# A change to a kernel

A Trainium2 kernel in Tile. Each change is traced through the code before it is run; then its result is given, and at the end why.

## The inputs

From the reference program:

~~~python
D_MODEL = 1024
BATCH = 1
SEQ = 1024
DEPTH = 2
N_MIXERS = 2
NORM_EPS = 1e-5
DILATED_GROUPS = ((128, 1), (512, 4), (2048, 16))
N_GROUPS = len(DILATED_GROUPS)
ATTN_HEADS = 8
HEAD_DIM = D_MODEL // ATTN_HEADS
ATTN_WIDTH = ATTN_HEADS * HEAD_DIM
ATTN_IN = N_GROUPS * 3 * ATTN_WIDTH
ATTN_BLOCK = 128
ROPE_THETA = 10000.0
GLA_HEADS = 4
GLA_KEY_DIM = D_MODEL // 2
GLA_VAL_DIM = D_MODEL
GLA_DK = GLA_KEY_DIM // GLA_HEADS
GLA_DV = GLA_VAL_DIM // GLA_HEADS
GLA_GATE_RANK = 16
GLA_GATE_NORMALIZER = 16.0
GLA_CHUNK = 64
GLA_IN = 2 * GLA_KEY_DIM + 2 * GLA_VAL_DIM + GLA_GATE_RANK
D_FF = 4 * D_MODEL
kernel_name = "hybrid_dilated_attn_gla_sqrelu"
_drawn_inputs = setup_inputs
def setup_inputs(seed: int = 0) -> dict:
    key = jax.random.key(seed)
    ks = jax.random.split(key, 16)
    n_attn = (DEPTH + 1) // N_MIXERS
    n_gla = DEPTH // N_MIXERS
    def w(k, shape, fan_in):
        return jax.random.normal(k, shape, jnp.float32) * (fan_in ** -0.5)
    def gain(k, shape):
        return 1.0 + 0.02 * jax.random.normal(k, shape, jnp.float32)
    return {
        "x": jax.random.normal(ks[0], (BATCH, SEQ, D_MODEL), jnp.float32),
        "norm_mix_w": gain(ks[1], (DEPTH, D_MODEL)),
        "norm_mlp_w": gain(ks[2], (DEPTH, D_MODEL)),
        "final_norm_w": gain(ks[3], (D_MODEL,)),
        "attn_w_in": w(ks[4], (n_attn, D_MODEL, ATTN_IN), D_MODEL),
        "attn_w_out": w(ks[5], (n_attn, ATTN_WIDTH, D_MODEL), ATTN_WIDTH),
        "gla_w_in": w(ks[6], (n_gla, D_MODEL, GLA_IN), D_MODEL),
        "gla_w_gate_up": w(ks[7], (n_gla, GLA_GATE_RANK, GLA_KEY_DIM), GLA_GATE_RANK),
        "gla_b_gate": 0.02 * jax.random.normal(ks[8], (n_gla, GLA_KEY_DIM), jnp.float32),
        "gla_norm_w": gain(ks[9], (n_gla, GLA_DV)),
        "gla_w_out": w(ks[10], (n_gla, GLA_VAL_DIM, D_MODEL), GLA_VAL_DIM),
        "mlp_w_up": w(ks[11], (DEPTH, D_MODEL, D_FF), D_MODEL),
        "mlp_w_down": w(ks[12], (DEPTH, D_FF, D_MODEL), D_FF),
    }
def setup_inputs(seed=0):
    import zlib
    import numpy as np
    out = dict(_drawn_inputs(seed))
    spreads = {}
    factors = {'norm_mix_w': 2.924,
     'final_norm_w': 9.054,
     'gla_b_gate': 8.0,
     'gla_norm_w': 20.291,
     'norm_mlp_w': 2.728}
    for name, (base, spread) in spreads.items():
        noise = np.random.default_rng([zlib.crc32(name.encode()), seed]).standard_normal(out[name].shape)
        drawn = base * np.exp(spread * noise) if base else spread * noise
        out[name] = __import__('jax').numpy.asarray(drawn.astype(out[name].dtype))
    for name, factor in factors.items():
        out[name] = (out[name] * factor).astype(out[name].dtype)
    return out
~~~

## The kernel

This version passes the check below. Parts that the changes do not touch are left out, as marked.

~~~python
import math
from collections import deque
from contextlib import ExitStack
import concourse.bass as bass
import concourse.tile as tile
from concourse import mybir
from concourse._compat import with_exitstack
F32 = mybir.dt.float32
F32R = mybir.dt.float32r
BF16 = mybir.dt.bfloat16
U32 = mybir.dt.uint32
U16 = mybir.dt.uint16
# ... lines 13 to 17 left out
P = 128
# ... lines 19 to 22 left out
HEADS = 8
HD = 128
AW = HEADS * HD
NG = 3
# ... lines 27 to 37 left out
def hybrid_trunk(ctx, tc, x, norm_mix, norm_mlp, norm_fin, a_in, a_out, g_in, g_up, g_b, g_nw,
                 g_out, m_up, m_down, tab, msk, gmask, ident_d, out):
    nc = tc.nc
    pe, act, dve, pool, sp = nc.tensor, nc.scalar, nc.vector, nc.gpsimd, nc.sync
    cst = ctx.enter_context(tc.tile_pool(name="cst", bufs=1))
    wk = ctx.enter_context(tc.tile_pool(name="wk", bufs=1))
    psp = ctx.enter_context(tc.tile_pool(name="psp", bufs=8, space=PSUM))
    drp = ctx.enter_context(tc.tile_pool(name="drp", bufs=1, space=DRAM))
    ctx.enter_context(tc.manual_schedule())
    def h8(shape, dt, name):
        return wk.tile(shape, dt, name=name, tag="h8", bufs=12)
    def k4(shape, dt, name):
        return wk.tile(shape, dt, name=name, tag="k4", bufs=25)
    def t2(shape, dt, name):
        return wk.tile(shape, dt, name=name, tag="t2", bufs=8)
    def r6(shape, name):
        return wk.tile(shape, F32, name=name, tag="r6", bufs=1)
    def sm(shape, name):
        return wk.tile(shape, F32, name=name, tag="sm", bufs=19)
# ... lines 57 to 101 left out
        def add(self, src, by=None):
# ... lines 103 to 156 left out
    def add_rows(w, k0, by=None):
# ... lines 158 to 170 left out
        sp.dma_start(t, bass.AP(tensor=row.tensor, offset=row.offset, ap=[[0, P], [1, D]]))
# ... lines 172 to 194 left out
    def row_rstd(rows):
        n = len(rows)
        ss = sm([P, n], "ss")
        for i, r in enumerate(rows):
# ... lines 199 to 201 left out
    def norm_scale(rows, wbc, order=(0, 512), step=512, y=None):
        y = row_rstd(rows) if y is None else y
        xn = [k4([P, D], F32, "xn") for _ in rows]
        for c in order:
            sl = slice(c, c + step)
            for i, r in enumerate(rows):
# ... lines 208 to 215 left out
    def dense_T(w, hT, half, done, more=None, first=None):
# ... lines 217 to 234 left out
        def at(tiles, k):
            n = 4 // len(tiles)
            return tiles[k // n][:, k % n, :]
# ... lines 238 to 244 left out
    wscr = [drp.tile([4 * P * D], U16, name=f"wscr{p}") for p in range(2)]
    class Halves:
        def __init__(self, xs, wbc, up, spill):
            self.xs, self.wbc, self.up, self.spill = xs, wbc, up, spill
            self.xn, self.y = {}, {}
            one = lambda name, dt: [h8([P, 4, 512], dt, name)]
# ... lines 251 to 264 left out
        def send(self, p):
            for i, t in enumerate(self.xn[p]):
                for k in range(2):
                    part = t2([P, D], U16, "half")
                    act.activation(part.rearrange("p (h c) -> p h c", h=2),
                                   t[:, 512 * k:512 * k + 512].bitcast(U16).rearrange("p (c h) -> p h c", h=2), AF.Copy)
                    pool.dma_start(wscr[p].rearrange("(k i p r) -> k i p r", k=2, i=2, p=P)[k, i], part)
        def flip(self, p):
            self.place(p)
            for k in range(2):
                o = self.a[p // 2, k][0].bitcast(U16)[:, :, 512 * (p % 2):512 * (p % 2) + 512]
                sp.dma_start(o, wscr[p][512 * 512 * k:512 * 512 * (k + 1)].rearrange("(r c) -> r c", c=512), transpose=True)
        def turn(self, p, pairs=(0, 2, 1, 3)):
            self.place(p)
            xn = self.xn[p]
            for kp in pairs:
# ... lines 281 to 435 left out
    class Up:
        OPERANDS = ("a11", "a12", "s2", "s1", "s3", "a22", "s4")
        flat = 3
        def __init__(self, i):
            self.w = m_up[i]
            self.count = NP
# ... lines 442 to 457 left out
        def first_stage(self, p):
            w = self.part.setdefault(p, {})
            w["a"] = self.two(F32R, "wah"), self.two(F32R, "wal")
            for k, r in enumerate(self.raw1.pop(p)):
# ... lines 462 to 469 left out
        def stage(self, p, s):
            if p >= self.count:
# ... lines 472 to 481 left out
            elif s == 2:
                if p < self.flat:
                    t = [self.two(F32, "t")]
                else:
                    t = h8([P, 4, 4, 128], F32, "t")
# ... lines 487 to 507 left out
        def product(self, p, s, ks=range(4)):
# ... lines 509 to 519 left out
            for k in ks:
                xh, xl = h.parts(k)
                for n, (u, v) in enumerate(((wh, xh), (wh, xl), (wl, xh))):
# ... lines 523 to 646 left out
    og = [drp.tile([S, NG, HD + 2], F32, name=f"og{h}") for h in range(HEADS)]
    oscr = drp.tile([S, D], F32, name="oscr")
    hscr = [[drp.tile([8 * P * HD], U16, name=f"hscr{h}_{n}") for n in range(2)] for h in range(4)]
    yscr = [[drp.tile([4 * P * DV], U16, name=f"yscr{h}_{p}") for p in range(NB // 2)] for h in range(GH - 1)]
# ... lines 651 to 656 left out
    class Values:
# ... lines 658 to 718 left out
        def product(self, n, blocks=range(4)):
# ... lines 720 to 725 left out
            for k in range(2):
                sh, sl = self.h[ORDER[q]].parts(2 * m + k)
                for t in blocks:
                    c = slice(128 * t, 128 * t + 128)
                    for v, (a, b) in enumerate(((sh, th), (sh, tl), (sl, th))):
# ... lines 731 to 773 left out
    class Mixed(Values):
# ... lines 775 to 782 left out
        def copy(self, name, s, t, g):
# ... lines 784 to 789 left out
            else:
                if t == 0:
                    self.quad[name] = h8([P, 4, 512], F32, "gq")
# ... lines 793 to 824 left out
    def at(t, fn, rank=5):
        agenda.setdefault(t, []).append((rank, fn))
# ... lines 827 to 836 left out
    def load_values(g, h):
        v = k4([P, NB, HD], F32, "v")
        c = slice(HD * h, HD * h + HD)
# ... lines 840 to 848 left out
    scale = HD ** -0.5
    pscr = [drp.tile([2 * P * 512], U16, name=f"pscr{n}") for n in range(8)]
    nscr = [0]
    class Attention:
# ... lines 853 to 863 left out
        def soft(self, j):
# ... lines 865 to 867 left out
            if j % 2 == 0:
                self.row = t2([P, 4, HD + 2], F32, "orow")
            for i in range(2):
                k0, n, m0 = keys_of(self.g, 2 * j + i)
                r = 2 * (j % 2) + i
                m = self.row[:, r, HD + 1:HD + 2]
                dve.tensor_tensor_reduce(pt[:, i, :128 * n], ps[:, i, :128 * n], masks[:, m0:m0 + 128 * n],
                                         -scale, 1e38, op0=OP.add, op1=OP.min, accum_out=m)
                act.activation(pt[:, i, :128 * n], pt[:, i, :128 * n], AF.Exp, scale=-1.0,
                               bias=m, accum_out=self.row[:, r, HD:HD + 1])
# ... lines 878 to 893 left out
        def halves(self, j):
# ... lines 895 to 897 left out
            words = tile_[:, 0, :].bitcast(U16).rearrange("p (i c h) -> p i h c", i=2, h=2)
            parts = tile_[:, 1, :].bitcast(U16)
# ... lines 900 to 905 left out
        def flip(self, j):
            tile_, row = self.st[j]
            scr = self.scr.pop(j)
            out = tile_[:, 0, :].bitcast(U16)
# ... lines 910 to 922 left out
        def values(self, j):
            tile_, row = self.st.pop(j)
            g, h = self.g, self.h
            if j % 2 == 0:
                self.po = bank("pO").rearrange("p (b d) -> p b d", d=HD)
# ... lines 928 to 935 left out
            if j % 2:
                act.activation(row[:, :, 0:HD], po, AF.Copy)
# ... lines 938 to 963 left out
    class Heads(Up):
        SLOTS = (0, 1, 3, 2, 6, 4, 5)
        flat = HEADS * NG
        def __init__(self, h):
            self.h = h
            self.raw, self.raw1, self.part, self.t, self.st = {}, {}, {}, {}, {}
            self.count = HEADS * NG
            self.w = a_in.rearrange("(kt p) (b c) -> p kt b c", p=P, c=AW)
            self.dst = {}
        def load(self, p):
            if p < self.count:
                h, g = divmod(p, NG)
                self.raw[p] = [k4([P, 4, 256], F32, "raw") for _ in range(2)]
                for k in range(2):
                    for b in range(2):
                        sp.dma_start(self.raw[p][k][:, :, 128 * b:128 * b + 128],
                                     self.w[:, 4 * k:4 * k + 4, 3 * g + b, HD * h:HD * h + HD])
        def column(self, p, b, half, bank_, e):
# ... lines 982 to 1002 left out
            at(clock[0] + (3 if p == self.count - 1 and half else 4), turn, 6)
# ... lines 1004 to 1033 left out
        def run_head(self, p):
            self.plan(p)
            if p:
                self.follow(p - 1, 14 * p, self.POINTS if p < self.count - 1 else self.SINGLE)
            for s in self.SLOTS:
                for half in range(2):
                    self.product(p, s, range(2 * half, 2 * half + 2))
                    advance()
        POINTS = (8, 8, 12, 12), (11, 12, 15, 16), (21, 21, 25, 25), (14, 14, 19, 19)
        SINGLE = (8, 10, 12, 14), (12, 14, 16, 18), (14, 16, 18, 20)
        def follow(self, p, c, points):
            h, g = divmod(p, NG)
            a = Attention(g, h, None, None)
            def begin():
                a.qT, a.kT = self.dst.pop((p, 0)), self.dst.pop((p, 1))
            at(c + points[0][0], begin, 0)
            a.plan(c, *points)
    def merge_load(h, half, rows=None, groups=slice(0, NG)):
        if rows is None:
            rows = (h8([P, 4, NG, HD + 2], F32, "rows") if h == HEADS - 1 and half else
                    r6([P, 4, NG, HD + 2], "rows"))
        sp.dma_start(rows[:, :, groups, :], og[h][512 * half:512 * half + 512, groups].rearrange("(t p) g c -> p t g c", p=P))
        return rows
    def merge_weights(rows):
        d = sm([P, 4, NG], "md")
        e = sm([P, 4, NG], "me")
        z = sm([P, 4], "mz")
        dve.tensor_reduce(z, rows[:, :, :, HD + 1], axis=AX.X, op=OP.min)
        dve.tensor_tensor(d, z.unsqueeze(2).to_broadcast([P, 4, NG]), rows[:, :, :, HD + 1], op=OP.subtract)
        act.activation(e, d, AF.Exp)
        return d, e, z
    def merge_shares(rows, d, e, z):
        dve.tensor_tensor(d, e, rows[:, :, :, HD], op=OP.mult)
        dve.tensor_reduce(z, d, axis=AX.X, op=OP.add)
        dve.reciprocal(z, z)
        dve.tensor_tensor(e, e, z.unsqueeze(2).to_broadcast([P, 4, NG]), op=OP.mult)
    def merge_scale(rows, e, t):
        for g in range(NG):
            act.activation(rows[:, t, g, 0:HD], rows[:, t, g, 0:HD], AF.Copy, scale=e[:, t, g:g + 1])
    def merge_join(rows, eng):
        o = t2([P, 4, HD], F32, "om")
        eng.tensor_tensor(o, rows[:, :, 0, 0:HD], rows[:, :, 1, 0:HD], op=OP.add)
        eng.tensor_tensor(o, o, rows[:, :, 2, 0:HD], op=OP.add)
        return o
    def merge(rows, d, e, z):
        merge_shares(rows, d, e, z)
        o12 = rows.rearrange("p t g c -> p (t g) c")[:, :, 0:HD]
        dve.tensor_tensor(o12, o12, e.rearrange("p t g -> p (t g)").unsqueeze(2).to_broadcast([P, NG * 4, HD]),
                          op=OP.mult)
        return merge_join(rows, dve)
    def merges(h, done):
        rows, part = {}, {}
        def load(half):
            rows[half] = merge_load(h, half)
        def start(half):
            part[half] = merge_weights(rows[half])
        def finish(half):
            done(h, half, merge(rows.pop(half), *part.pop(half)))
        return load, start, finish
    oT1 = {}
    def second(n, kp):
        if (n, kp) not in oT1:
            oT1[n, kp] = (k4([P, 2, 512], F32R, "o1h"), k4([P, 2, 512], F32R, "o1l"))
        return oT1[n, kp]
    def t_half1(p, kp, o):
        hi, lo = second(p // 2, kp)
        sl = slice(256 * (p % 2), 256 * (p % 2) + 256)
        transpose_pair(lambda k, i: o[i][:, 128 * k:128 * k + 128], hi[:, :, sl], lo[:, :, sl])
    def t_head(h, half, o):
        kp, k = divmod(h - 4, 2)
        hi, lo = second(half, kp)
        ps = bank("pT")
        for b in range(4):
            pe.transpose(ps[:, 128 * b:128 * b + 128], o[:, b, :], ident)
        split(hi[:, k, :], lo[:, k, :], ps)
    reached = set()
    def merged(h, half, o):
        if h < 4:
            halved(o, hscr[h][half], 4, HD)
        elif h < HEADS - 1:
            sp.dma_start(oscr[512 * half:512 * half + 512, HD * h:HD * h + HD].rearrange("(b p) c -> p b c", p=P), o)
        else:
            def last():
# ... lines 1117 to 1127 stand in the diff
                       y.rearrange("p b c -> p (b c)").bitcast(U16).rearrange("p (b c h) -> p b h c", b=n, h=2), AF.Copy)
        pool.dma_start(scr.rearrange("(b p c) -> p b c", b=n, p=P), part.rearrange("p (b c) -> p b c", b=n))
    def flip_gla(t, h, p):
        sp.dma_start(t.rearrange("p k t -> p (k t)").bitcast(U16).rearrange("p (k r) -> p k r", k=2),
                     yscr[h][p].rearrange("(r c) -> r c", c=DV), transpose=True)
    def ahead_k4(p):
        t = k4([P, 4, 256], F32, "ol")
        for h in range(2):
            flip_gla(t[:, 2 * h:2 * h + 2, :], h, p)
        return t
    def plan_merges(h, c):
        rows, part = {}, {}
        def load(half):
            rows[half] = merge_load(h, half)
        def weigh(half):
            part[half] = merge_weights(rows[half])
        def join(half):
            del part[half]
            merged(h, half, merge_join(rows.pop(half), dve))
        for half in range(2):
            t = c + 14 + 11 * half
            if half == 0:
                at(t - 4, lambda: rows.update({0: merge_load(h, 0, None, slice(0, 2))}))
                at(t, lambda: merge_load(h, 0, rows[0], slice(2, NG)))
            else:
                at(t + (4 if h == HEADS - 2 else 0), lambda: load(1))
            if half and h == HEADS - 2:
                t += 8
            if half and h < HEADS - 2:
                t += 1
            at(t + 4, lambda half=half: weigh(half), 9)
            at(t + 5, lambda half=half: merge_shares(rows[half], *part[half]), 9)
            for n in range(4):
                at(t + 6 + n, lambda half=half, n=n: merge_scale(rows[half], part[half][1], n), 9)
            at(t + (11 if h == HEADS - 2 and not half else 10), lambda half=half: join(half), 9)
    x0 = [h8([P, 2, D], F32, "x0") for _ in range(NB // 2)]
    vals = Values()
    def rows0(b):
        return x0[b // 2][:, b % 2, :]
    def load_rows(*bs):
        for b in bs:
            sp.dma_start(rows0(b), x[0, 128 * b:128 * b + 128, :])
    wbc, row = k4([P, D], F32, "wbc"), k4([P, D], F32, "row")
    ones = t2([P, P], F32, "ones")
    warm = t2([P, 512], BF16, "warm")
    eps = sm([P, 1], "eps")
    pool.memset(warm, 0.0)
    dve.memset(row, 0.0)
    dve.memset(ones, 1.0)
    dve.memset(eps, EPS)
    act.preload_act_table_set("natural_log_exp_and_others")
    for c in (0, 512):
        sp.dma_start(x0[0][:, 0, c:c + 512], x[0, 0:128, c:c + 512])
    sp.dma_start(row[0:1, :], norm_mix[0:1, :])
    sp.dma_start(ident, ident_d)
    raw0 = k4([P, 2, 512], F32, "raw")
    for k in range(2):
        sp.dma_start(raw0[:, k:k + 1, :], cols(a_in, 2 * AW, 512, 4 + k, 1))
    vals.load(1)
    load_rows(1)
    vals.load(2)
    vals.load(3)
    load_rows(2, 3, 4, 5)
    vals.load(14)
    vals.load(15)
    load_rows(6, 7)
    sp.dma_start(masks, msk)
    idle, spread = bank("warm"), {}
    def run_in(n):
        for _ in range(n):
            pe.matmul(idle, warm[:, 0:P], warm, start=True, stop=True)
    def bc(half):
        ps = spread[half] = bank("pw")
        pe.matmul(ps, ones, row[:, 512 * half:512 * half + 512], start=True, stop=True)
    def wc(half):
        act.activation(wbc[:, 512 * half:512 * half + 512], spread[half], AF.Copy)
    hs = Halves(x0, wbc, vals, None)
    for name in ("a12", "a11"):
        vals.h[name] = Split(hs.one(name + "h", F32R), hs.one(name + "l", F32R))
    for half in range(2):
# ... lines 1208 to 1484 left out
    vals.total(5)
    vals.rounded(5)
    vals.remain(5)
    vals.load(6)
    vals.load(7)
    vals.total(6)
    for c in range(2):
        hs.sum2(c)
    hs.cut("s2", 0)
    vals.rounded(6)
    hs.cut("s2", 1)
    vals.remain(6)
    vals.load(8)
    vals.product(4)
    vals.prep(7)
    hs.sum4()
    vals.product(5)
    for c in range(2):
        hs.cut("s4", c)
    vals.load(9)
    for n in range(6, 8):
        vals.sums(n)
        if n == 7:
            for c in range(2):
                hs.cut("s3", c)
        vals.load(n + 4)
        vals.product(n)
        vals.prep(n + 2)
        if n == 6:
            hs.sum3()
        else:
            for c in range(2):
                hs.cut("a22", c)
    vals.load(12)
    plan = [n for n in range(8, vals.STEPS) if n // 14 not in vals.ahead or n % 14 > 1]
    plan += range(vals.STEPS, vals.STEPS + 5)
    for i, n in enumerate(plan[:-5]):
        if n == 12:
            ctab = h8([P, 2, S], F32, "tab")
            sp.dma_start(ctab[:, 0, :], tab[:, 0, :])
            sp.dma_start(ctab[0:64, 1, :], tab[64:128, 1, :])
            sp.dma_start(ctab[64:128, 1, :], tab[0:64, 1, :])
        if n == vals.STEPS - 2:
            heads = Heads(vals.h)
            heads.load(0)
            heads.stage(0, 0)
            heads.stage(0, 1)
        if n == vals.STEPS - 1:
            heads.stage(0, 2)
            heads.stage(0, 3)
        if n % 14 == 2 and n // 14 in vals.ahead:
            for t in range(4):
                vals.add("c21", "B", t, n // 14 - 1)
        vals.sums(n)
        vals.prep(plan[i + 2])
        vals.load(plan[i + 5])
        vals.product(n)
    for t in range(4):
        vals.add("c21", "B", t, NG - 1)
    class Turned:
        def __init__(self, o, src_x):
            self.o, self.n, self.src_x, self.loaded = o, 0, src_x, set()
            self.xs = []
            self.t = ([h8([P, 2, S], F32R, "oTh") for _ in range(2)], [h8([P, 2, S], F32R, "oTl") for _ in range(2)])
        def load_x(self, tb):
            if tb < NB and tb not in self.loaded:
                self.loaded.add(tb)
                while len(self.xs) < 4:
                    self.xs.append(h8([P, 2, D], F32, "xs"))
                sp.dma_start(self.xs[tb // 2][:, tb % 2, :], self.src_x[128 * tb:128 * tb + 128, :])
        def turn(self, p):
            if self.n == p < 4:
                self.n += 1
                t = self.o[p]
                for kp in range(2):
                    hi, lo = (x[kp][:, :, 256 * p:256 * p + 256] for x in self.t)
                    split(hi, lo, t[:, 2 * kp:2 * kp + 2, :])
    ol = []
    turned = Turned(ol, x[0])
    for p in range(heads.count):
        h, g = divmod(p, NG)
        if g == 1 and h:
            plan_merges(h - 1, 14 * p)
        if p == heads.count - 1:
# ... lines 1569 to 1581 stand in the diff
            steps.popleft()()
            now[0] += 1
            run_due()
    def tail():
        c = clock[0]
        heads.follow(heads.count - 1, c, ((8, 8, 9, 10), (10, 11, 12, 13), (12, 13, 14, 15)))
        load, start, finish = merges(HEADS - 1, merged)
        rows = {}
        advance()
        def early(half):
            t = rows[half] = h8([P, 4, 512], F32, "ol2")
            sp.dma_start(t[:, :, 0:384], oscr[512 * half:512 * half + 512, 512:896].rearrange("(b p) c -> p b c", p=P))
        at(c + 4, lambda: early(0))
        at(c + 16, lambda: early(1))
        for i, (half, h) in enumerate(((0, 4), (0, 5), (0, 6), (1, 4), (1, 5), (1, 6))):
            at(c + (13 + 3 * i if half == 0 else 21 + i), lambda half=half, h=h: t_head(h, half, rows[half][:, :, HD * (h - 4):HD * (h - 4) + HD]))
        at(c + 15, lambda: (load(0), load(1)), 9)
        at(c + 18, lambda: start(0))
        at(c + 19, lambda: finish(0))
        at(c + 20, lambda: start(1))
        at(c + 21, lambda: finish(1))
        steps.extend([advance] * 42)
    tail()
    def out_proj(layer, wbc_row, o, up):
        oT, xs, load_x = o.t, o.xs, o.load_x
        load_x(0)
        load_x(1)
        rate[0] = 2 - layer
        W.limit = 4
        o.turn(0)
        w = W.take(4)
        def add_block(tb, lhs, w, n, quiet=False, woven=False):
            last = tb == NB - 1 and n == 1
            ps = bank("pd")
            for k in range(4):
                a, b = lhs(k)
                wh, wl = w[k]
                mm3(ps, a, b, wh[:, 512 * n:512 * n + 512], wl[:, 512 * n:512 * n + 512], k == 0, k == 3)
                if last:
                    W.free(1)
                if woven and k % 2:
                    steps.popleft()()
            xx = xs[tb // 2][:, tb % 2, 512 * n:512 * n + 512]
            if woven:
                tick()
            dve.tensor_tensor(xx, ps, xx, op=OP.add)
            if quiet:
                W.pump()
            elif not woven:
                tick()
        for tb in range(NB):
            if not layer and tb == 1:
                o.turn(1)
            if tb % 2 == 0:
                if layer or tb:
                    o.turn(tb // 2 + 1)
                if layer and tb < 4:
                    o.o.append(ahead_k4(tb // 2 + 2))
            load_x(tb + 2)
            if tb == (NB - 4 if layer else 3):
                W.limit = 6
            if tb == NB - 1:
                W.limit = 8
            for n in range(2):
                add_block(tb, lambda k: tuple(t[k // 2][:, k % 2, 128 * tb:128 * tb + 128] for t in oT), w, n,
                          layer == 0 and tb == NB - 1 and n == 1, layer == 0 and tb + n == 0)
        drain_to((layer, 0))
        W.limit = 5
        w = W.take(4)
        wbc = load_norm_w(wbc_row)
        st = Halves(xs, wbc, up, xmid)
        for tb in range(NB):
            if tb == 2:
                drain_to((layer, 1))
            for n in range(2):
                if n:
                    st.middle(tb)
                add_block(tb, lambda k: tuple(t[:, k % 2, 128 * (tb % 4):128 * (tb % 4) + 128]
                                              for t in oT1[tb // 4, k // 2]), w, n)
            st.after(tb)
# ... lines 1662 to 1664 left out
    class Down:
# ... lines 1666 to 1677 left out
        def load(self, n):
# ... lines 1679 to 1684 left out
            if q in (1, 2):
                kept = self.br if q == 1 else self.tc
                if m % 2 == 0:
                    kept.append(h8([P, 4, 512], F32, "kept"))
# ... lines 1689 to 1720 left out
        def product(self, n, blocks=range(4)):
# ... lines 1722 to 1727 left out
            for k in range(2):
                for t in blocks:
                    c = slice(128 * t, 128 * t + 128)
                    for v, (a, b) in enumerate(((sh, th), (sh, tl), (sl, th))):
# ... lines 1732 to 1737 left out
        def load_x(self, p):
            self.xs[p] = h8([P, 2, D], F32, "xs")
# ... lines 1740 to 1973 left out
    def load_head(scr, h, name):
        t = h8([P, NB, DV], F32, name)
# ... lines 1976 to 2104 left out
    def gla_keys(h):
# ... lines 2106 to 2111 left out
        for half in range(2):
# ... lines 2113 to 2135 left out
            if h == GH - 1 and half:
                ol.extend(ahead_k4(p) for p in range(2))
                W.limit = 6
            dense_T(w[0], hT, half, k_done, None, late and (lambda: start_gates(1)))
            if h == GH - 1 and half:
                turn1.append(Turned(ol, xscr))
# ... lines 2142 to 2144 left out
    ol, turn1 = [], []
# ... lines 2146 to 2149 left out
    lg = h8([P, S + 512], F32R, "lg")
# ... lines 2151 to 2154 left out
    for half in range(2):
        ps = bank("pd")
        for kt in range(KT):
            if half and kt == 4:
                start_gates(0)
            for n, t in enumerate(hT[half][kt // 4].parts(kt % 4)):
# ... lines 2161 to 2169 left out
    for h in range(GH):
        rows = []
        later(3, lambda: rows.extend((load_head(gvscr, h, "V"), load_head(ggscr, h, "gG"))))
# ... lines 2173 to 2180 left out
def _tables():
    import numpy as np
    inv = (10000.0 ** (-np.arange(0, HD, 2, dtype=np.float64) / HD)).astype(np.float32)
# ... lines 2184 to 2215 left out
~~~

## The check

Each version is built for the chip and then run in the instruction-level simulator with its race detector on. The run must end, and the outputs must be finite and agree with the reference within bounds. A version can fail by a data race, a semaphore race, a deadlock, NaN or inf, wrong values, a read of memory that it has not written, or a refusal by the build. The simulator fills memory that was never written with NaN and refuses most reads of bytes that still belong to an earlier tile. Tile gives a tile its slot at its first write; tiles of one tag take their slots in the order in which the code first writes them, while other ready work may be reordered; a deadlock over slots is found when the kernel is built.

## Change 1, to the kernel above

~~~diff
--- before.py
+++ after.py
@@ -1117,11 +1117,15 @@
                 t_head(h, half, o)
                 reached.add((0, half))
             at(clock[0] + 7, last)
-    def ahead_h8(pairs):
-        t = h8([P, 4, 512], F32, "ol")
-        for h in range(4):
-            sp.dma_start(t[:, h, :].bitcast(U16), hscr[h][pairs].rearrange("(r c) -> r c", c=HD), transpose=True)
-        return [t[:, :, 0:256], t[:, :, 256:512]]
+    flat = {}
+    def flip_heads(half, heads):
+        if half not in flat:
+            flat[half] = h8([P, 4, 512], F32, "ol")
+        t = flat[half]
+        for h in heads:
+            sp.dma_start(t[:, h, :].bitcast(U16), hscr[h][half].rearrange("(r c) -> r c", c=HD), transpose=True)
+        if heads[-1] == 3:
+            ol.extend([t[:, :, 0:256], t[:, :, 256:512]])
     def halved(y, scr, n, c):
         part = t2([P, 2 * n * c], U16, "half")
         act.activation(part.rearrange("p (b h c) -> p b h c", b=n, h=2),
@@ -1569,13 +1573,13 @@
             for k in range(0, KT, 2):
                 add_rows(a_out, k)
             c = 14 * p
-            for t in (1, 2, 3, 6):
+            for t in (1, 2, 6, 7):
                 at(c + t, W.dma, 8)
-            at(c + 4, lambda: ol.extend(ahead_h8(0)), 8)
-            for t in (5, 6, 8, 10):
+            for half, t, some in ((0, 3, (0, 1)), (0, 5, (2, 3)), (1, 17, (0, 1)), (1, 18, (2, 3))):
+                at(c + t, lambda half=half, some=some: flip_heads(half, some), 9)
+            for t in (5, 6, 9, 11):
                 at(c + t, lambda: W.prep(dve), 7)
             at(c + 12, lambda: turned.turn(0), 7)
-            at(c + 17, lambda: ol.extend(ahead_h8(1)), 9)
         heads.run_head(p)
     def drain_to(mark):
         while mark not in reached:
~~~

### Trace

1. The diff, in order.
   - Hunk 1 removes `ahead_h8(pairs)`, which made one `h8` tile "ol" with four transposing `sp` DMAs. It adds a dictionary `flat` and `flip_heads(half, heads)`, which makes that tile on the first call, flips only the heads given, and extends `ol` when `heads[-1] == 3`.
   - Hunk 2 concerns p = 23, c = 322. `W.dma` moves from offsets 1, 2, 3, 6 to 1, 2, 6, 7. The flips of half 0 go from offset 4 to offsets 3 and 5. The flips of half 1 go from 17 to 17 and 18. `W.prep` moves from 5, 6, 8, 10 to 5, 6, 9, 11.

2. Shapes and bytes. `t` is [128, 4, 512] F32, 8 KiB per partition. `t[:, h, :].bitcast(U16)` is [128, 1024]. `hscr[h][half]` holds 8·128·128 = 131072 U16 words, viewed as (1024, 128) and transposed to [128, 1024]. The dtype is 2 bytes, the destination is SBUF and the row offset inside the tile is 2048·h bytes, a multiple of 32. The issuing engine is `sp`. The Trainium skill's DMA page restricts the plain transpose to HWDGE with such a destination, and every new call keeps to that.

3. Are all four heads written for both halves? The call list is (0, (0,1)), (0, (2,3)), (1, (0,1)), (1, (2,3)). Half 0 fills rows 0, 1 at 325 and rows 2, 3 at 327. Half 1 fills rows 0, 1 at 339 and rows 2, 3 at 340. Each list ends with head 3 exactly once, so `ol` grows by two at 327 and by two at 340, and half 0 comes first. Entry order is the same as in the old code: ol[0], ol[1] are columns 0:256 and 256:512 of half 0, and ol[2], ol[3] are those of half 1.

4. Do the lambdas see the right values? `lambda half=half, some=some` binds both at creation, and `t` is used only in the call of `at`. The loop leaves `half` = 1 in the outer function. Later printed outer uses run their own `for half in range(2)`, and nested functions take `half` as a parameter or rebind it. `flat` at function level does not collide with `flat = 3` in `Up` or `flat = HEADS * NG` in `Heads`, since methods read `self.flat`, which is looked up on the class.

5. Is `ol` the right list when the lambdas run? `flip_heads` closes over the outer name. `ol = []` precedes the loop and `turned = Turned(ol, x[0])` holds the same object. The later `ol, turn1 = [], []` comes after `tail()`. In `tail`, c = 336 and there are 42 or more further ticks. Offsets 17 and 18 from 322 are 339 and 340, well inside them.

6. Is each half tile complete before its reader is traced? `turned.turn(0)` runs at 334 and needs `ol[0]`, there since 327. It reads `t[:, 2*kp:2*kp+2, :]` for kp = 0, 1, all four rows written. `o.turn(1)` is at tb = 1 of `out_proj`, `turn(2)` at tb = 2 and `turn(3)` at tb = 4. `ol[2]` exists from 340. Should the projection begin before 340? `steps.extend([advance] * 42)` queues the remaining ticks, and a tick happens per k pair in the woven block and per block later. Here the number of ticks by tb = 2 matters. In block (0, 0) two woven pops and one `tick()` occur, and later ones depend on `tick` and `rate`, partly left out. The old code also made the entry at 339, so the new entry is one tick later.

7. That one tick deserves a count. `rate[0] = 2 - layer` = 2 for layer 0. `tail` calls `advance()` once. From 337, 340 needs three further advances. Block (0,0) gives two `steps.popleft()()` calls at k = 1 and 3, then a `tick()`. Blocks (0,1), (1,0) and (1,1) each tick before `turn(2)` at tb = 2. Even at one advance per tick that is 6, so 340 is reached before `turn(2)`.

8. Are the scratch sources written first? `halved(o, hscr[h][half], 4, HD)` runs from `merged` for h < 4. The last of these is head 3, planned at p = 13, c = 182, half 1: t = 182 + 25 + 1 = 208, join at 218. The first flip is at 325. Reader and writer use the same DRAM tile, so Tile's dependency tracking adds the wait on the `pool` DMA.

9. Could transposes overlap on two streams? The skill's DMA page says that two transposing streams in flight corrupt silently. All printed transposes (`flip`, `flip_gla`, `flip_heads`) are issued by `sp`; the `pool.dma_start` calls are plain copies. Splitting the batch adds no second stream.

10. Slot of the first "ol" tile. Its first write moves from 326 to 325. Tag `h8` has 12 slots. At 326 the last head has finished product slots 0 and 1 (a11, a12). At 325 it has finished slot 0 and one half of slot 1. Could the tile have relied on a12's release? `SLOTS` begins 0, 1 and `OPERANDS[0]` is "a11", whose `one(...)` pair lies in `h8`. After 324 both a11 tiles are done on `pe`, so two slots are on offer and one is needed. The `sp` wait points at matmuls traced earlier, which need nothing queued behind it. If `W.dma` tiles used `h8`, two of them plus ol at 325 equal the old count of three at 325.

11. Slot of the second tile. First write stays at 339, before `early(0)` at 340, rank 5. `early(0)` now stands on `sp` between the two flip pairs. If it waits for a slot, might that slot be the unfinished "ol" half 1? That tile was taken one tick earlier, and its readers come after; the old program had it live across `early(0)` too. Relative order of first writes (turned tiles at 334, ol at 339, ol2 at 340) is unchanged.

12. Weights. Loads at 323, 324, 328, 329 and preps at 327, 328, 331, 333: prep k follows load k every time (at 328 prep 2, rank 7, uses the load of 324). Load 3 at 328 precedes prep 3 at 331, and load 4 at 329 precedes prep 4 at 333. `W.take(4)` runs after `tail`. The body of `W` is left out; total counts are unchanged, four loads and four preps. Holding loads later only eases the slots between 325 and 328.

13. Weighing. No operand, dtype or total changes; all reads are of bytes written under the same names. The riskiest new access is the first `sp` transpose into "ol" at 325, a tick earlier in the `h8` rotation, and it is covered by the a11 products that `run_head` finishes by 324. What remains is the hidden tag use of `W` and of other `h8` users. The forecast is that the version passes.

Verdict before the run: it passes the check (chance of passing: 85 in 100).

### Result

The version passed the check. It also gave the right result on a Trainium2 chip.

## Why change 1 passed

A near version deadlocked:

~~~text
DeadlockException: Deadlock detected!
Tile ol_7133 (needed by I-7134, InstDmaTransposeAnt from kernel.py::1126) is waiting for a slot of tag 'h8' of pool 'wk' (bufs=12); all of that tag's slots are held by a11h_164, a11l_165, a12h_162, a12l_163, a22h_801, a22l_802, s1h_558, s1l_559, s2h_639, s3h_764, s4h_717, tab_949.
If the tiles on a line above must be live at the same time, raise bufs= for their tag or give some of them another tag.
  line 2219, in kernel: with _tile.TileContext(nc) as tc:
~~~

From that version to this one:

~~~diff
--- before.py
+++ after.py
@@ -1570,16 +1570,13 @@
         if g == 1 and h:
             plan_merges(h - 1, 14 * p)
-        if p >= heads.count - 3:
-            half = p == heads.count - 1
-            some = range(4) if half else range(2 * (p - heads.count + 3), 2 * (p - heads.count + 3) + 2)
-            for i, q in enumerate(some):
-                at(14 * p + 5 + i // 2, lambda half=half, q=q: flip_heads(int(half), (q,)), 8)
         if p == heads.count - 1:
             for k in range(0, KT, 2):
                 add_rows(a_out, k)
             c = 14 * p
-            for t in (1, 2, 3, 4):
+            for t in (1, 2, 6, 7):
                 at(c + t, W.dma, 8)
-            for t in (5, 6, 8, 10):
+            for half, t, some in ((0, 3, (0, 1)), (0, 5, (2, 3)), (1, 17, (0, 1)), (1, 18, (2, 3))):
+                at(c + t, lambda half=half, some=some: flip_heads(half, some), 9)
+            for t in (5, 6, 9, 11):
                 at(c + t, lambda: W.prep(dve), 7)
             at(c + 12, lambda: turned.turn(0), 7)
~~~

`ol` is an `h8` tile, and its first write is a transposing `sp.dma_start`. That tag has 12 slots. The near run's message shows all twelve held: eight by `a11h`/`a11l`, `a12h`/`a12l`, `a22h`/`a22l` and `s1h`/`s1l`, and one each by `s2h`, `s3h`, `s4h` and `tab`. The products of every `run_head` pass, up to p = 23, read the seven operands of `OPERANDS`; the readers of `tab` are not printed.

The near version made its first flip at `14*p + 5` for p = `heads.count - 3` = 21, tick 299. The passes p = 22 and p = 23, both of head 7, still had to read a11 and the other six operands, so none of the operands' slots could come free before them. `sp` also issues `Heads.load`, so later weight loads likely queued behind the blocked transpose and closed the cycle; the message names only the slot wait.

Here the first flip stands at 322 + 3 = 325. `SLOTS` begins with 0 and `OPERANDS[0]` is `a11`, so `run_head` issues the two a11 products of the last pass, p = 23, before tick 324. The last readers of `a11h` and `a11l` thus precede the transpose and free their slots without anything queued behind it. The deciding rule, from the message and Tile's slot rule, is that under `manual_schedule` a first write must wait only for readers that need nothing queued behind it.

All flips remain on `sp`, so the transposes form one stream.

The trace in hindsight. The forecast was right. Step 10 decided it: after the last head's a11 products "two slots are on offer and one is needed" at 325. The near message confirms that `a11h` and `a11l` are separate `h8` tiles. Step 8 (last `hscr` join at 218), step 7 (340 reached before `turn(2)`) and step 12 (each prep after its load) recount correctly. Steps 7 and 12 leaned on the left-out bodies of `tick` and `W`, and step 10 on an unseen tag for `W`. The pass settles that these cause no slot cycle; the chip run also gave the right result.

To carry over. When a DMA that first writes a pooled tile moves earlier, list the holders of that tag at the new tick and check that one has had its last reader issued, with no reader depending on work queued behind that DMA.
